# A change to a kernel

A Trainium2 kernel in raw Bass. Each change is traced through the code before it is run; then its result is given, and at the end why.

## The inputs

From the reference program:

~~~python
D_MODEL = 1024
BATCH = 1
SEQ = 512
DEPTH = 1
CHUNK = 64
N_MEM = 256
HEAD_DIM = 64
D_MIX = D_MODEL
FOX_HEADS = D_MIX // 2 // HEAD_DIM
CHK_HEADS = D_MIX // 2 // HEAD_DIM
D_FOX = FOX_HEADS * HEAD_DIM
D_CHK = CHK_HEADS * HEAD_DIM
LEFT_CHUNKS = 8
BAND = (LEFT_CHUNKS + 1) * CHUNK
MAX_REL = 128
N_REL = 2 * MAX_REL + 1
Q_BLOCK = 128
MEM_HEADS = 4
MEM_HEAD_DIM = D_MODEL // MEM_HEADS
D_FF = 4 * D_MODEL
EPS = 1e-6
D_IN = 3 * D_FOX + FOX_HEADS + 3 * D_CHK
D_MIX_2 = D_MODEL
ATT_HEADS = 8
ATT_KV_HEADS = 2
ATT_HEAD_DIM = 64
WINDOW = 128
ATT_BLOCK = 128
GLA_HEADS = 4
GLA_DK = 64
GLA_DV = 128
GLA_GATE_RANK = 16
GLA_TAU = 16.0
GLA_CHUNK = 64
PEER_HEADS = 8
PEER_QDIM = 256
N_KEYS = 128
N_EXPERTS = N_KEYS * N_KEYS
PEER_TOPK = 16
PEER_BLOCK = 128
NORM_EPS = 1e-6
ATT_Q_W = ATT_HEADS * ATT_HEAD_DIM
ATT_KV_W = ATT_KV_HEADS * ATT_HEAD_DIM
GLA_QK_W = GLA_HEADS * GLA_DK
GLA_V_W = GLA_HEADS * GLA_DV
IN_WIDTH = sum(IN_SIZES)
_drawn_inputs = setup_inputs
def setup_inputs(seed=0):
    out = dict(first_inputs(seed))
    for name, value in second_inputs(seed + 1).items():
        if name != "x":
            out[name + "_2"] = value
    return out
def setup_inputs(seed=0):
    import zlib
    import numpy as np
    out = dict(_drawn_inputs(seed))
    spreads = {}
    factors = {'b_ada_2': 6.126,
     'norm1_w_2': 8.0,
     'attn_sinks_2': 8.0,
     'gla_gate_bias_2': 8.0,
     'gla_norm_w_2': 8.0,
     'norm2_w_2': 8.0,
     'peer_wq_2': 7.655,
     'peer_subkeys_2': 7.643,
     'peer_u_2': 8.0,
     'peer_v_2': 7.606,
     'final_norm_w_2': 2.736}
    for name, (base, spread) in spreads.items():
        noise = np.random.default_rng([zlib.crc32(name.encode()), seed]).standard_normal(out[name].shape)
        drawn = base * np.exp(spread * noise) if base else spread * noise
        out[name] = __import__('jax').numpy.asarray(drawn.astype(out[name].dtype))
    for name, factor in factors.items():
        out[name] = (out[name] * factor).astype(out[name].dtype)
    return out
~~~

## The kernel

This version passes the check below. Parts that the changes do not touch are left out, as marked.

~~~python
import math
from contextlib import ExitStack
import numpy as np
import concourse.bass as bass
from concourse import mybir
F32 = mybir.dt.float32
F32R = mybir.dt.float32r
BF16 = mybir.dt.bfloat16
U32 = mybir.dt.uint32
ALU = mybir.AluOpType
ACT = mybir.ActivationFunctionType
AX = mybir.AxisListType
P = 128
TOK = 512
NB = TOK // P
D = 1024
KT = D // P
COLS = 512
HALF = 256
# ... lines 20 to 32 left out
GLA_HEADS = 4
# ... lines 34 to 36 left out
GLA_HALVES = [1, 2, 4, 8, 16, 32, 64, 128, 256]
# ... lines 38 to 52 left out
W_SLOTS = 3
# ... lines 54 to 83 left out
def build(nc, A, out):
    ctx = ExitStack()
    with ctx:
        def sb(name, shape, dt=F32):
            return ctx.enter_context(nc.sbuf_tensor(name, shape, dt))
        def sem(name):
            return ctx.enter_context(nc.semaphore(name))
        pair = [ctx.enter_context(nc.psum_tensor(f"bank{2 * i}_{2 * i + 1}", [P, 2 * COLS], F32)) for i in range(4)]
        bank = [pair[i // 2][:, i % 2 * COLS:(i % 2 + 1) * COLS] for i in range(8)]
        X = sb("x_res", [P, NB, D])
        XN = sb("x_norm", [P, NB, D])
        def below(*shapes):
            with ExitStack() as inner:
                return [inner.enter_context(nc.sbuf_tensor(name, shape, dt)) for name, shape, dt in shapes]
        HTH, = below(("h_T_high", [P, KT, TOK], F32R))
        HT = sb("h_T", [P, KT, TOK])
        HTL, = below(("h_T_low", [P, KT, TOK], F32R))
        GATE = sb("gate_rows", [P, 2, D])
        levelmask = sb("level_masks", [P, 8, P])
        FINROW = sb("final_gain_row", [P, D])
        WS, = below(("weights_split", [P, W_SLOTS, KT * COLS], F32R))
        W = sb("weights", [P, W_SLOTS, KT * COLS])
        _, WFL, WFH = below(("mixer_parts", [P, 14848], F32), ("w_forget_low", [P, KT * 72], F32R),
# ... lines 107 to 135 left out
        ssy = sb("gla_sum_sq", [P, NB, GLA_HEADS])
        rsy = sb("gla_rstd", [P, NB, GLA_HEADS])
        def area(lo, n, **dims):
            v = AREA[:, lo:lo + n]
# ... lines 140 to 144 left out
        cneg = AREA[:, 12544:12800].bitcast(BF16)
        cposh = [AREA[:, 12800 + 256 * i:13056 + 256 * i].bitcast(BF16) for i in range(2)]
        cnegh = [AREA[:, 13312 + 256 * i:13568 + 256 * i].bitcast(BF16) for i in range(2)]
        relb = area(13824, 2048, b=COLS)
        MX, memT = area(0, 2048, b=D), area(2048, 2048, b=MEM)
        mkT, mv, mqT = area(4096, 2048, b=MEM), area(6144, 2048, b=D), area(8192, 4096, b=TOK)
        aqT, akT, av = area(0, 2048, b=TOK), area(2048, 512), area(2560, 512, b=P)
        gqT, gkT = area(3072, 1024, b=TOK), area(4096, 1024, b=TOK)
        gv, gg = area(5120, 2048, b=COLS), area(7168, 2048, b=COLS)
        decay = area(9216, 1024, b=TOK)
        attd = area(10240, 2048, b=COLS)
        atto = area(12288, 3072, b=COLS)
        glrT = AREA[0:GLA_RANK, 15360:15872]
        wq = area(0, 16384, b=KT * COLS)
        pqT = W[:, 1, 0:2048].rearrange("p (a b) -> p a b", b=P)
        pqT12 = XN[:].rearrange("p a b -> p (a b)").rearrange("p (i b t) -> p i b t", i=16, b=2)
        pqT3 = area(0, 12 * P, b=P)
        pqT3a = GROW[:, 4 * P:8 * P].rearrange("p (a b) -> p a b", b=P)
        def query_T(b, i):
            if b == 0:
                return pqT[:, i, :]
            if b < 3:
                return pqT12[:, i, b - 1, :]
            return pqT3a[:, i, :] if i < 4 else pqT3[:, i - 4, :]
        subT = W[:, 1, 2048:4096].rearrange("p (a b) -> p a b", b=N_KEYS)
        left = NWROW[:].rearrange("p (a b) -> p a b", b=N_KEYS)
        prob, probT, biased = (SCR[:, lo:lo + n].rearrange("p (a b) -> p a b", b=COLS)
                               for lo, n in ((0, 2048), (2048, 1024), (3072, 1024)))
        def score_bank(u):
            return bank[(2, 7)[u % 2]] if u < U_CHK or u >= U_SWA else bank[(0, 1, 2, 7)[u % 4]]
        def turn_bank(b, i):
            return bank[(4, 2, 4, 6)[b] + i]
        def woven_proj(g):
            return G_CHK <= g < G_CHK + 12 or G_GQ <= g < G_OUT2
# ... lines 179 to 185 stand in the diff
            return bank[(6, 7, 4, 5)[b]]
# ... lines 187 to 192 stand in the diff
        gq2 = HT[:, 0:4, :].rearrange("p (a j) t -> p a j t", a=2)
        gk2 = HT[:, 4:8, :].rearrange("p (a j) t -> p a j t", a=2)
        def scr(lo, n, dt=None, **dims):
            v = SCR[:, lo:lo + n]
            v = v.bitcast(dt) if dt else v
            return v.rearrange("p (a b) -> p a b", **dims) if dims else v
        topv, topi = scr(0, 256, b=TOPK), scr(256, 256, U32, b=TOPK)
        topf, bestv = scr(512, 64, b=TOPK), scr(576, 128, b=TOPK)
        bestp, bestf, eid = scr(704, 32, U32, b=TOPK), scr(736, 32, b=TOPK), scr(768, 32, b=TOPK)
        gates, expert = [scr(lo, 128, b=TOPK) for lo in (800, 1872)], scr(928, 256, U32, b=SLOTS)
        hid, wgt = scr(1184, 128), scr(1312, 128)
        gsum, ginv = scr(1448, 8), scr(1456, 8)
        iota = scr(1480, CAND)
        cand, candl, cande = (scr(1536 + 2 * CAND * i, 2 * CAND, b=CAND) for i in range(3))
        uring = [W[:, 2 * (k // 4), D * (k % 4):D * (k % 4 + 1)] for k in range(RING)]
        vring = [AREA[:, lo:lo + D] for lo in (1536, 2560, 4096, 5120, 6144, 7168, 8192, 9216)]
        onehot = [t[:, 0:TOPK * CAND].rearrange("p (k c) -> p k c", c=CAND)
                  for t in (levelmask[:].rearrange("p a b -> p (a b)"), SCR[:, 2048:3072])]
        token, acc, rowsum = [pair[2 - b % 2] for b in range(NB)], pair[2], SCR[:, 3072:4096]
        wdiag = GROW[:, 0:4 * P].rearrange("p (a b) -> p a b", b=P)
        early = [XN[:, 0, :], GROW[:], FINROW[:], rowsum]
        def up_slot(b, r):
            return early[r % RING] if b == 0 and r < EARLY and r % RING < 4 else uring[r % RING]
        def at_pe(b, r):
            return b < NB - 1 or r < TAIL or r % 2 == 1
        summed = [(b, r) for b in range(NB) for r in range(SLOTS) if at_pe(b, r)]
        def turn_of(b, r):
            return (SLOTS * b + r) // RING
        x_landed = [sem(f"x_landed{b}") for b in range(NB)]
        consts_landed, c_landed, rows_landed = map(sem, ("consts_landed", "c_landed", "rows_landed"))
        row1_landed, row2_landed, row3_landed, mem_landed, mem_squared, sub_landed = map(sem, ("row1_landed", "row2_landed", "row3_landed", "mem_landed", "mem_squared", "sub_landed"))
        w_landed = [sem(f"w_landed{i}") for i in range(W_SLOTS)]
        ada_landed = [sem(f"ada_landed{i}") for i in range(3)]
# ... lines 226 to 240 left out
        fade_in, fade_out, gq_ready, gk_ready = map(sem, ("fade_in", "fade_out", "gq_ready", "gk_ready"))
        ga_done, ga_masked, ga_copied, ga_out = map(sem, ("ga_done", "ga_masked", "ga_copied", "ga_out"))
# ... lines 243 to 255 left out
        def columns(name, first, step=1):
            src = A[name].rearrange("i p c -> p i c")
            return [src[:, first:first + step + 1:step, lo:lo + KT * HALF // 2] for lo in (0, KT * HALF // 2)]
# ... lines 259 to 284 left out
        def _(sp):
# ... lines 286 to 295 left out
            for c in range(C_END):
# ... lines 297 to 299 left out
                to = W[:, c % W_SLOTS, 0:math.prod(shape[1:])]
                if len(shape) == 3:
                    to = to.rearrange("p (i c) -> p i c", c=shape[-1])
                sp.dma_start(to, chunks[c]).then_inc(w_landed[c % W_SLOTS], 16)
# ... lines 304 to 332 left out
            sp.wait_ge(gq_ready, len(GLA_HALVES))
# ... lines 334 to 352 left out
        def _(pool):
# ... lines 354 to 358 left out
            def split(c):
                raw, high, low = split_parts(c)
                pool.wait_ge(w_landed[c % W_SLOTS], 16 * (c // W_SLOTS + 1))
                link(pool.tensor_copy(high, raw))
                pool.tensor_tensor(low, raw, high.bitcast(F32), ALU.subtract).then_inc(w_split, 1)
# ... lines 364 to 369 left out
            link(pool.tensor_copy(WFH[:], wf))
            pool.tensor_tensor(WFL[:], wf, WFH[:].bitcast(F32), ALU.subtract).then_inc(f_split, 1)
            split(2)
            pool.memset(ones[:], 1.0)
            pool.memset(onesb[:], 1.0)
            pool.memset(headsel[:], 0.0)
            link(pool.memset(winb[:], 0.0))
            pool.wait_ge(ident_ready, 1)
            pool.tensor_copy(identb[:], ident[:])
            link(pool.affine_select(winb[:, P:2 * P], winb[:, P:2 * P], [[-1, P]], ALU.is_ge, NEG, 0, 1))
            link(pool.affine_select(winb[:, 0:P], winb[:, 0:P], [[1, P]], ALU.is_gt, NEG, 0, -1))
            for part in range(3):
                rows = headsel[32 * part:32 * part + HEADS, :]
                link(pool.affine_select(rows, rows, [[-1, HEADS]], ALU.not_equal, 1.0, 0, 1))
            pool.memset(cpos, 0.0)
            link(pool.memset(cneg, 0.0))
            pool.sem_inc(masks_ready, 1)
            for c in by_pool[3:]:
                if c == C_FF1 + 1:
                    pool.wait_ge(xn_ready, BLOCKS[N_FF] + 4)
                if c == C_IN2 + 2:
                    pool.wait_ge(x_ready, 3 * NB)
                split(c)
            pool.wait_ge(proj_done, G_OUT2)
            link(pool.memset(levelmask[:], 1.0))
            link(pool.tensor_copy(levelmask[:, 0, :], ident[:]))
            for n, m in enumerate(GLA_HALVES[:7]):
                g = levelmask[:, n + 1, :].rearrange("p (g r) -> p g r", r=2 * m)
                G = P // (2 * m)
                link(pool.affine_select(g, g, [[0, G], [1, 2 * m]], ALU.is_ge, 0.0, -m, 0))
                link(pool.affine_select(g, g, [[-2 * m, G], [0, 2 * m]], ALU.is_ge, 0.0, 0, 1))
                link(pool.affine_select(g, g, [[2 * m, G], [0, 2 * m]], ALU.is_ge, 0.0, m - 1, -1))
            pool.sem_inc(level_ready, 1)
            def keys(l):
# ... lines 404 to 410 stand in the diff
            pool.wait_ge(go_ready, NB)
            pool.iota(iota, [[1, CAND]], 0, 0, allow_small_or_imprecise_dtypes=True).then_inc(claimed, 1)
            def up_row(b, r):
                k, turn = r % RING, turn_of(b, r)
                if r % (SLOTS // QUARTERS) == 0:
                    pool.wait_ge(expert_ready, QUARTERS * b + r // (SLOTS // QUARTERS) + 1)
                if r == 4 and b == 0:
                    pool.wait_ge(proj_done, late("out", NB - 1, 0) + 1)
                if r == EARLY and b == 0:
                    pool.wait_ge(proj_done, late("out", NB - 1, 1) + 1)
                if turn > 0:
                    pool.wait_ge(u_free[k], turn)
                index = bass.IndirectOffsetOnAxis(ap=expert[:, b % 2, r:r + 1], axis=0)
                pool.indirect_dma_start(up_slot(b, r), None, A["peer_u"], index).then_inc(u_landed[k], 16)
            def down_row(b, r):
                k, turn = r % RING, turn_of(b, r)
                if turn == 0 and k in (0, 2, 6):
                    pool.wait_ge(proj_done, late("query", 1, (3, 7, 11)[(0, 2, 6).index(k)]) + 1)
                if turn > 0:
                    pool.wait_ge(v_free[k], turn)
                index = bass.IndirectOffsetOnAxis(ap=expert[:, b % 2, r:r + 1], axis=0)
                pool.indirect_dma_start(vring[k], None, A["peer_v"], index).then_inc(v_landed[k], 16)
            for n in range(NB * SLOTS + LAG):
                if n >= LAG:
                    down_row((n - LAG) // SLOTS, (n - LAG) % SLOTS)
                if n < NB * SLOTS:
                    up_row(n // SLOTS, n % SLOTS)
        @block.scalar
        def _(act):
            steps = [0]
            def link(ins):
                steps[0] += 1
                ins.then_inc(act_step, 1)
                act.wait_ge(act_step, steps[0])
# ... lines 445 to 459 left out
            def transposed(n, scale, bias=None):
                for k in range(KT):
# ... lines 462 to 468 left out
                    else:
                        ins = act.copy(high, src)
# ... lines 471 to 484 left out
            def evac(g, dst, rows=P, width=COLS, scale=1.0, lo=0):
                act.wait_ge(proj_done, g + 1)
                src = proj_bank(g)[0:rows, lo:lo + width]
                act.activation(dst, src, ACT.Copy, scale=scale).then_inc(proj_out, 1)
            def evac_post(s, first, following):
                for half in range(2):
                    for b in range(NB):
# ... lines 492 to 494 left out
                        to, t = XN[:, b, half * COLS:(half + 1) * COLS], psq[:, s, b, half:half + 1]
                        if s == 2:
                            act.wait_ge(ff_added, NB * half + b + 1)
                            act.activation(bank[NB * half + b][:], to, ACT.Square, accum_out=t).then_inc(proj_out, 1)
                        else:
                            src = bank[g % 4][:]
                            act.wait_ge(proj_done, g + 1)
                            link(act.copy(to, src))
# ... lines 503 to 525 left out
            def attention(lo, hi, woven=None):
                for u in range(lo, hi + 4):
                    v = u - 4
                    if v >= lo:
                        n = unit(v)[3]
                        act.wait_ge(pt_done, v + 1)
                        if v - 2 >= lo:
                            act.wait_ge(pv_done, v - 1)
                        act.copy(probT[:, v % 2, 0:n], bank[3 + v % 2][:, 0:n]).then_inc(pt_ready, 1)
                    if woven is not None:
                        woven(u)
                    if u < hi:
# ... lines 538 to 540 left out
                        if u - 4 >= lo:
# ... lines 542 to 623 left out
            for r in range(2):
# ... lines 625 to 629 left out
                if r == 0:
                    for i in range(2 * NB):
                        act.wait_ge(proj_done, G_FF2 + i + 1)
                        act.copy(XN[:, i % NB, (i // NB) * COLS:(i // NB + 1) * COLS], bank[i][:]).then_inc(proj_out, 1)
# ... lines 634 to 643 left out
            link(act.activation(fade[0], decay, ACT.Abs))
            link(act.activation(fade[0], fade[0], ACT.Exp, scale=-1.0))
            act.activation(fade[0], fade[0], ACT.Ln, bias=1.0).then_inc(z_log, 1)
            for b in range(NB):
                evac(G_AV + b, av[:, b, :], width=P, lo=P)
            def faded(l):
                if l < FADE_DVE:
                    act.wait_ge(fade_in, l + 1)
                    link(act.activation(fade[l], fade[l], ACT.Abs))
                else:
                    m = GLA_HALVES[l]
                    if l == 8:
                        act.wait_ge(gq_ready, 3)
                        act.wait_ge(gk_ready, 3)
                    for j in range(2):
                        for lo in range(0, TOK, 2 * m):
                            ins = act.activation(fade[l][:, j, lo:lo + 2 * m], decay[:, j, lo:lo + 2 * m], ACT.Abs, scale=-1.0,
                                                 bias=decay[:, j, lo + m - 1:lo + m])
                    link(ins)
                act.activation(fade[l], fade[l], ACT.Exp, scale=-1.0 / GLA_TAU).then_inc(fade_out, 1)
            def gate_projections(u):
                l = (u - U_SWA - 2) // 4
                if (u - U_SWA) % 4 == 2 and 0 <= l < FADE_SWA:
                    faded(l)
                n = (u - U_SWA) // 2 - 1
                if (u - U_SWA) % 2 == 0 and 0 <= n < 2:
                    evac(G_GQ + n, gqT[:, n, :], scale=HD ** -0.5)
                elif (u - U_SWA) % 2 == 0 and 2 <= n < 4:
                    evac(G_GQ + n, gkT[:, n - 2, :])
                elif (u - U_SWA) % 4 == 0 and U_SWA + 12 <= u <= U_SWA + 24:
                    b = (u - U_SWA) // 4 - 3
                    act.wait_ge(proj_done, G_GG + b + 1)
                    act.activation(gg[:, b, :], proj_bank(G_GG + b)[:], ACT.Silu).then_inc(proj_out, 1)
            attention(U_SWA, U_END, gate_projections)
            act.wait_ge(pv_done, U_END)
            def gate_row(i):
                for half in range(2):
                    act.wait_ge(gate_done, 2 * i + half + 1)
                    act.copy(GATE[:, i, half * COLS:(half + 1) * COLS], bank[6 + half][:]).then_inc(gate_ready, 1)
            def quadrants(l, b):
# ... lines 684 to 697 stand in the diff
            def go_root(b):
                act.wait_ge(go_ss, b + 1)
                act.activation(ssy[:, b, :], ssy[:, b, :], ACT.Sqrt, scale=1.0 / GLA_DV, bias=epsc[:]).then_inc(go_rms, 1)
            faded(5)
            gate_row(0)
            faded(6)
            gate_row(1)
            faded(7)
            faded(8)
            for l in (6, 7):
                for b in range(NB):
                    quadrants(l, b)
            act.wait_ge(gq_ready, 8)
            act.wait_ge(gk_ready, 8)
            go_square(0)
            cross(0)
            cross(1)
            go_root(0)
            cross(2)
            cross(3)
            go_square(1)
            def evac_late(kind, b, part=None):
                for i in part or range(16 if kind == "query" else 2):
                    g = late(kind, b, i)
                    half = slice(i * COLS, (i + 1) * COLS)
                    if kind == "mixed":
                        evac(g, HT[:, 4 * i:4 * i + 4, b * P:(b + 1) * P])
                    elif kind == "out":
                        evac(g, XN[:, b, half])
                    elif kind == "query":
                        if b == 0:
                            evac(g, query_T(b, i), width=P)
                        else:
                            act.wait_ge(proj_done, g + 1)
                            act.copy(query_T(NB - 1, i), bank[g % 4][:, 2 * P:3 * P])
                            act.copy(pqT12[:, i, :, :], bank[g % 4][:, 0:2 * P].rearrange("p (b t) -> p b t", b=2)).then_inc(proj_out, 1)
# ... lines 734 to 758 left out
            def sum_out(b):
# ... lines 760 to 762 left out
                for half in range(2):
                    act.copy(rowsum[:, half * COLS:(half + 1) * COLS], bank[half][:]).then_inc(acc_out, 1)
# ... lines 765 to 841 left out
        def _(pe):
# ... lines 843 to 850 left out
            def begin(g, at=None):
                if g >= 4:
                    pe.wait_ge(proj_out, g - 1 if woven_proj(g) else g - 3)
                return proj_bank(g) if at is None else bank[at]
# ... lines 855 to 864 left out
            def tile_T(c, g, x, lo, m, width, wait=None):
                w, ps = arrived(c), begin(g)
                for k in range(KT):
                    if wait is not None:
                        pe.wait_ge(ht_ready, wait + k + 1)
                    ins = three(ps[0:m, 0:width], [t[:, k * HALF + lo:k * HALF + lo + m] for t in w],
# ... lines 871 to 898 left out
            def attention(lo, hi, woven=None):
                def scores(u):
                    kind, h, b, n = unit(u)
                    ps = score_bank(u)[:, 0:n]
                    if kind in ("fox", "swa"):
                        if u - 2 >= lo:
                            pe.wait_ge(p_ready, u - 1)
                    elif u - 4 >= lo:
# ... lines 907 to 926 left out
                def turn(u):
                    n = unit(u)[3]
                    pe.wait_ge(p_ready, u + 1)
                    if u - 2 >= lo:
# ... lines 931 to 934 left out
                def mix(u):
                    kind, h, b, n = unit(u)
                    pe.wait_ge(pt_ready, u + 1)
                    if u - 2 >= lo:
# ... lines 939 to 951 left out
                for u in range(lo, hi + 4):
                    if u < hi:
                        scores(u)
                    if lo <= u - 3 < hi:
                        turn(u - 3)
                    if u - 4 >= lo:
# ... lines 958 to 987 left out
            def memory_keys(lo, hi):
                for j in range(lo, hi):
                    w, ps = plain_half(C_MK[j // 2]), begin(G_MK[j])[:, 0:MEM]
                    for k in range(KT):
                        if j == 0:
                            pe.wait_ge(ht_ready, KT * N_MEM + k + 1)
                        at = k * HALF + j % 2 * P
                        ins = pe.matmul(ps, w[:, at:at + P], memT[:, k, :], start=(k == 0), stop=(k == KT - 1))
# ... lines 996 to 1051 left out
            for r in range(2):
# ... lines 1053 to 1055 left out
                for n in range(2):
# ... lines 1057 to 1059 left out
                    for i, b in order:
                        k0 = KT // 2 * i
                        w = arrived(C_FF2 + C_ROUND * r + 4 * n + i)
                        at = NB * n + b
                        if i == 0:
                            begin(first + at)
                        for k in range(KT // 2):
                            ins = three(bank[at].rearrange("p (i c) -> p i c", i=2), [t[:, k0 + k, b * P:(b + 1) * P] for t in (FHH, FHL)],
# ... lines 1068 to 1109 left out
                elif (u - U_SWA) % 2 and n < 12:
                    tok_half(C_GG, G_GG, h, (n - 4) // 2, n % 2, NB)
            pe.wait_ge(z_log, 1)
            attention(U_SWA, U_END, gate_projections)
            def part(k, q, ki, qi, h):
                r = slice((h % 2) * HD, (h % 2 + 1) * HD)
                return k[r, h // 2, ki * P:(ki + 1) * P], q[r, h // 2, qi * P:(qi + 1) * P]
            def gate_row(i):
                pe.wait_ge(diag_ready, i + 1)
                if i == 1:
                    pe.wait_ge(gate_ready, 2)
                for half in range(2):
                    pe.matmul(bank[6 + half][:], ones[:], diag[i][:, half * COLS:(half + 1) * COLS],
                              start=True, stop=True).then_inc(gate_done, 1)
            def level_free(n):
                l, b = n // NB, n % NB
                if l == 0:
                    pe.wait_ge(ga_out, b + 1)
                elif l < MASKED_DVE:
                    pe.wait_ge(ga_masked, (l - 1) * NB + b + 1)
                else:
                    pe.wait_ge(ga_copied, (l - MASKED_DVE) * NB + b + 1)
            pe.wait_ge(proj_out, G_OUT2)
            pe.wait_ge(y_done, U_END)
            for n in range(8 * NB):
                l, b = n // NB, n % NB
                if l == 0:
                    kk, qq = gkT, gqT
                else:
                    kk, qq = gk2[:, (l - 1) % 2], gq2[:, (l - 1) % 2]
                    if b == 0:
                        pe.wait_ge(gq_ready, l)
                        pe.wait_ge(gk_ready, l)
                if n >= 3:
# ... lines 1144 to 1150 stand in the diff
            crossing = [(0, 1), (2, 3), (0, 2), (0, 3), (1, 2), (1, 3)]
            def cross(i):
                ki, qi = crossing[i]
                l = 8 if i < 2 else 9
                pe.wait_ge(gq_ready, l)
                pe.wait_ge(gk_ready, l)
                if i < 3:
                    level_free(8 * NB - 3 + (i + 1) % 3)
                else:
# ... lines 1160 to 1172 stand in the diff
            pe.wait_ge(gate_ready, 4)
            pe.wait_ge(ga_masked, (MASKED_DVE - 1) * NB)
            pe.wait_ge(ga_copied, NB + 1)
            mixed_values(0)
            for i in range(4):
                cross(i)
            pe.wait_ge(ga_out, NB + 1)
            mixed_values(1)
            def key_scores(b, q):
                pe.wait_ge(sub_landed, 16)
                pe.wait_ge(proj_out, late("query", min(b, 1), 4 * q + 3) + 1)
                if QUARTERS * b + q >= 2:
                    pe.wait_ge(top_done, QUARTERS * b + q - 1)
                for s in range(4):
                    ins = pe.matmul(bank[6 + q % 2][:, s * P:(s + 1) * P], query_T(b, 4 * q + s), subT[:, 4 * q + s, :],
                                    start=True, stop=True)
                ins.then_inc(sub_done, 1)
            def token_rows(b):
                if b == 0:
                    pe.wait_ge(go_ready, NB)
                for k in range(KT):
                    ins = pe.transpose(token[b][:, k * P:(k + 1) * P], HT[:, k, b * P:(b + 1) * P], ident[:])
                ins.then_inc(token_ready, 1)
            def add_rows(b):
                def turn(n, rows, first=False, last=False):
                    done = summed.index((b, rows[0]))
                    for i, r in enumerate(rows):
                        pe.wait_ge(wdiag_ready, n * len(rows) + (done + i + 1))
                        pe.wait_ge(v_landed[r % RING], n * 16 + 16 * (turn_of(b, r) + 1))
                        for half in range(2):
                            ins = pe.matmul(bank[half][:], wdiag[:, (done + i) % 4, :], vring[r % RING][:, half * COLS:(half + 1) * COLS],
                                            start=(first and i == 0), stop=(last and i == len(rows) - 1))
                        ins.then_inc(v_free[r % RING], 1)
                def turns(g, h):
# ... lines 1207 to 1230 left out
            def group(kind, b, i):
# ... lines 1232 to 1247 left out
                else:
# ... lines 1249 to 1251 left out
                    for k in range(KT):
                        at = k * COLS + (i % 4) * P
                        ins = pe.matmul(ps[:, 0:tokens.stop - tokens.start], wq[:, i // 4, at:at + P], HT[:, k, tokens],
# ... lines 1255 to 1260 left out
            pe.wait_ge(ga_out, NB + 2)
# ... lines 1262 to 1264 left out
            pe.wait_ge(ga_out, NB + 4)
# ... lines 1266 to 1268 left out
            pe.wait_ge(ga_out, NB + 5)
            mixed_values(2)
            pe.wait_ge(ga_out, NB + 6)
# ... lines 1272 to 1280 left out
        def _(dve):
# ... lines 1282 to 1290 left out
            def normed(n):
                for b in range(NB):
# ... lines 1293 to 1295 left out
                    dve.tensor_scalar(XN[:, b, :], X[:, b, :], rstd[:, i:i + 1], None, ALU.mult).then_inc(xn_ready, 1)
            def split(*cs):
                for c in cs:
                    raw, high, low = split_parts(c)
                    dve.wait_ge(w_landed[c % W_SLOTS], 16 * (c // W_SLOTS + 1))
                    link(dve.tensor_copy(high, raw))
                    dve.tensor_tensor(low, raw, high.bitcast(F32), ALU.subtract).then_inc(w_split_v, 1)
            def split_T(n, scale=None):
                for k in range(KT):
# ... lines 1305 to 1308 left out
                    else:
                        ins = dve.scalar_tensor_tensor(out=low, in0=src, scalar=scale[:, k:k + 1], in1=high.bitcast(F32),
                                                       op0=ALU.mult, op1=ALU.subtract)
                    ins.then_inc(ht_ready, 1)
            def add_rounds(n, b):
                to = XN[:, b, n * COLS:(n + 1) * COLS]
                dve.wait_ge(proj_done, G_FF2 + G_ROUND + NB * n + b + 1)
                dve.tensor_tensor(to, to, bank[NB * n + b][:], ALU.add).then_inc(ff_added, 1)
            def split_pair(p):
                for k in range(KT):
# ... lines 1319 to 1321 left out
                    dve.scalar_tensor_tensor(out=low, in0=bank[4 + j % 4][:, 0:2 * P], scalar=gcol[:, GC_FF, k:k + 1],
                                             in1=high.bitcast(F32), op0=ALU.mult, op1=ALU.subtract).then_inc(ht_ready, 1)
            def normed_late(b):
# ... lines 1325 to 1327 left out
                dve.tensor_scalar(XN[:, b, :], X[:, b, :], rstd[:, i:i + 1], None, ALU.mult).then_inc(xn_ready, 1)
# ... lines 1329 to 1335 left out
            def add_post(s, landed, value, following):
                dve.wait_ge(landed, value)
                for b in range(NB):
# ... lines 1339 to 1345 left out
                    link(dve.scalar_tensor_tensor(out=XN[:, b, :], in0=XN[:, b, :], scalar=prstd[:, s, b:b + 1],
                                                  in1=GROW[:], op0=ALU.mult, op1=ALU.mult))
# ... lines 1348 to 1362 left out
            def head_decays(h):
                dve.tensor_scalar(cposh[h % 2][0:72, :], cpos[0:72, :], headsel[0:72, h:h + 1], None, ALU.mult)
                dve.tensor_scalar(cnegh[h % 2][0:72, :], cneg[0:72, :], headsel[0:72, h:h + 1], None, ALU.mult).then_inc(head_ready, 1)
            def attention(lo, hi, woven=None):
                for u in range(lo, hi + 4):
                    if woven is not None:
                        woven(u)
                    if u < hi:
# ... lines 1371 to 1373 left out
                        if kind == "chk":
# ... lines 1375 to 1377 left out
                            if u - 2 >= lo:
# ... lines 1379 to 1381 left out
                            dve.tensor_scalar(mx, mx, -1.0, None, ALU.mult).then_inc(mx_ready, 1)
                        elif kind == "swa":
                            link(dve.tensor_reduce(mx, src, AX.X, ALU.max))
                            dve.tensor_scalar(mx, mx, sinks[:, h:h + 1], -1.0, ALU.max, ALU.mult).then_inc(mx_ready, 1)
# ... lines 1386 to 1390 left out
                    if v >= lo:
# ... lines 1392 to 1398 left out
                        at = h * w + (COLS if kind == "chk" else 0)
                        dve.tensor_scalar(XN[:, b, at:at + w], bank[5 + v % 2][:, 0:w], rinv[:, v:v + 1], None,
                                          ALU.mult).then_inc(y_done, 1)
# ... lines 1402 to 1404 left out
            def modulate(r):
                dve.wait_ge(ada_landed[r % 3], 16 * (r // 3 + 1))
                dve.tensor_tensor_reduce(out=ada[:, r % 3, :], in0=ada[:, r % 3, :], in1=crow, scale=1.0, scalar=0.0,
                                         op0=ALU.mult, op1=ALU.add, accum_out=mod[:, r:r + 1]).then_inc(ada_used, 1)
# ... lines 1409 to 1415 left out
            link(dve.tensor_tensor_scan(fc, fe, fz, 0.0, ALU.mult, ALU.add))
            for part in range(3):
# ... lines 1418 to 1421 left out
                dve.tensor_scalar(cneg[rows, :], low[rows, :], -1.0, None, ALU.mult)
# ... lines 1423 to 1430 left out
            def norm_y(b, half):
# ... lines 1432 to 1435 left out
                return dve.tensor_scalar(y, y, rstd[:, i:i + 1], None, ALU.mult)
            attention(U_FOX, U_MEM, chunk_splits)
            for b in range(MB):
# ... lines 1439 to 1441 left out
                dve.tensor_scalar(MX[:, b, :], MX[:, b, :], rstd[:, i:i + 1], None, ALU.mult).then_inc(xn_ready, 1)
# ... lines 1443 to 1454 left out
            for i in range(2 * C_ROUND):
# ... lines 1456 to 1464 left out
                        add_rounds(0, b)
                if C_FF1 + i + 3 < C_IN2:
                    split(C_FF1 + i + 3)
                if i == 0:
                    dve.wait_ge(c_ready, 1)
                if i < 24:
                    modulate(2 * i)
                    modulate(2 * i + 1)
                elif i == 24:
                    dve.wait_ge(ada_used, 48)
                    link(dve.tensor_tensor(mod[:], mod[:], bada[:], ALU.add))
                    for n, (scale, gc) in enumerate(((8, GC_ATT2), (32, GC_PEER))):
                        dve.scalar_tensor_tensor(out=scol[:, n, :], in0=mod[:, scale:scale + KT], scalar=1.0, in1=gcol[:, gc, :],
                                                 op0=ALU.add, op1=ALU.mult)
            add_post(2, row2_landed, 16, N_ATT2)
            split(C_IN2 + 3, C_IN2 + 4, C_IN2 + 5)
            dve.wait_ge(z_log, 1)
            link(dve.scalar_tensor_tensor(out=decay, in0=decay, scalar=0.0, in1=fade[0], op0=ALU.min, op1=ALU.subtract))
            link(dve.memset(fade[1][:, 0, :], 1.0))
            for j in range(2):
                dve.tensor_tensor_scan(fade[0][:, j, :], fade[1][:, 0, :], decay[:, j, :], 0.0, ALU.mult, ALU.add).then_inc(decay_ready, 1)
            dve.wait_ge(decay_ready, 2)
            link(dve.tensor_copy(decay, fade[0]))
            split(C_IN2 + 8)
            dve.wait_ge(rows_landed, 80)
            def fading(l):
                m = GLA_HALVES[l]
                src = decay.rearrange("p j (g r) -> p j g r", r=2 * m)
                dst = fade[l].rearrange("p j (g r) -> p j g r", r=2 * m)
                for j in range(2):
                    ins = dve.tensor_tensor(dst[:, j], src[:, j], src[:, j, :, m - 1:m].broadcast_to(src[:, j].shape), ALU.subtract)
                ins.then_inc(fade_in, 1)
            def queries(l):
# ... lines 1498 to 1504 stand in the diff
                    fading(l)
                if u in (U_SWA + 29, U_SWA + 31):
                    dve.wait_ge(proj_done, G_OUT2)
                    queries((u - U_SWA - 29) // 2)
                if u in (U_SWA + 20, U_SWA + 27):
                    i = (u - U_SWA - 20) // 7
                    for k in range(KT):
                        at = 16 + 24 * i + k
                        ins = dve.tensor_scalar(diag[i][:, k * P:(k + 1) * P], ident[:], mod[:, at:at + 1], None, ALU.mult)
                    ins.then_inc(diag_ready, 1)
                if (u - U_SWA) % 4 == 2 and U_SWA + 18 <= u <= U_SWA + 30:
                    b = (u - U_SWA - 18) // 4
                    dve.wait_ge(proj_out, G_GG + b + 1)
                    dve.tensor_tensor(gg[:, b, :], gg[:, b, :], NWROW[:], ALU.mult).then_inc(gg_ready, 1)
            attention(U_SWA, U_END, gate_rows)
            dve.wait_ge(level_ready, 1)
            for n in range(MASKED_DVE * NB):
                l, b = n // NB, n % NB
                if b == 0 and l >= 2:
                    queries(l)
# ... lines 1525 to 1538 stand in the diff
            dve.wait_ge(gg_ready, NB)
            def mixer_norm(b):
                dve.wait_ge(go_sq, b + 1)
                dve.tensor_reduce(ssy[:, b, :], masked[:, b, :].rearrange("p (h e) -> p h e", h=GLA_HEADS), AX.X, ALU.add).then_inc(go_ss, 1)
                dve.wait_ge(go_rms, b + 1)
                link(dve.reciprocal(rsy[:, b, :], ssy[:, b, :]))
                for h in range(GLA_HEADS):
                    s = slice(h * GLA_DV, (h + 1) * GLA_DV)
                    ins = dve.scalar_tensor_tensor(out=XN[:, b, COLS + h * GLA_DV:COLS + (h + 1) * GLA_DV], in0=value_bank(b)[:, s],
                                                   scalar=rsy[:, b, h:h + 1], in1=gg[:, b, s], op0=ALU.mult, op1=ALU.mult)
                ins.then_inc(go_ready, 1)
            def add_mixed(b):
                dve.wait_ge(proj_out, late("out", b, 1) + 1)
                link(dve.tensor_tensor(XN[:, b, :], XN[:, b, :], GATE[:, 0, :], ALU.mult))
                dve.tensor_tensor(X[:, b, :], X[:, b, :], XN[:, b, :], ALU.add).then_inc(x_ready, 1)
            mixer_norm(0)
            mixer_norm(1)
            add_mixed(0)
            reciprocal_root(N_PEER, 0)
            mixer_norm(2)
            mixer_norm(3)
            def best_half(vals, pos, src, rest, n):
                for i in range(n):
                    ins = dve.max(vals[:, i, 0:8], src(i))
                link(ins)
                for i in range(n):
                    dve.max_index(pos[:, i, 0:8], vals[:, i, 0:8], src(i))
                    ins = dve.match_replace(rest[:, i, :], vals[:, i, 0:8], src(i), -3e38)
                return ins
            def other_half(vals, pos, rest, n):
                for i in range(n):
                    ins = dve.max(vals[:, i, 8:16], rest[:, i, :])
                link(ins)
                for i in range(n):
                    ins = dve.max_index(pos[:, i, 8:16], vals[:, i, 8:16], rest[:, i, :])
                return ins
            def sums(dst, first, second):
                off = 0
                for a0, na, nb in CAND_PARTS:
                    for h in range(2) if na > 1 else (slice(0, 2),):
                        if na > 1:
                            shape = [P, na, nb]
                            to = dst[:, h, off:off + na * nb].rearrange("p (a b) -> p a b", b=nb)
                            ins = dve.tensor_tensor(to, first[:, h, a0:a0 + na, None].broadcast_to(shape),
                                                    second[:, h, None, 0:nb].broadcast_to(shape), ALU.add)
                        else:
                            ins = dve.tensor_tensor(dst[:, :, off:off + nb], second[:, :, 0:nb],
                                                    first[:, :, a0:a0 + 1].broadcast_to([P, 2, nb]), ALU.add)
# ... lines 1587 to 1590 left out
            def pick(b, q, step):
# ... lines 1592 to 1598 left out
                elif step == 2:
                    sums(cand, halves_v[:, 0, hs], halves_v[:, 1, hs])
                    link(dve.tensor_copy(topf, topi[:, ls, :]))
                    link(dve.tensor_scalar(halves_i[:, 0], halves_i[:, 0], float(N_KEYS), None, ALU.mult))
# ... lines 1603 to 1606 left out
                else:
# ... lines 1608 to 1611 left out
                    for i in range(2):
                        ins = dve.tensor_tensor(onehot[i], iota[:, None, :].broadcast_to(shape),
                                                bestf[:, i, :, None].broadcast_to(shape), ALU.is_equal)
                    link(ins)
                    for i in range(2):
                        ins = dve.tensor_tensor(onehot[i], onehot[i], cande[:, i, None, :].broadcast_to(shape), ALU.mult)
# ... lines 1618 to 1623 left out
                    dve.tensor_tensor(gates[b % 2][:, hs], bestv[:, hs], bestv[:, hs, 0:1].broadcast_to([P, 2, TOPK]), ALU.subtract).then_inc(gate_in, 1)
            def hidden(b, r):
                k, turn = r % RING, turn_of(b, r)
                dve.wait_ge(u_landed[k], 16 * (turn + 1))
                dve.tensor_tensor_reduce(out=up_slot(b, r), in0=up_slot(b, r), in1=token[b][:], scale=1.0, scalar=0.0,
                                         op0=ALU.mult, op1=ALU.add, accum_out=hid[:, r:r + 1]).then_inc(u_free[k], 1)
# ... lines 1630 to 1632 left out
            def normalise(b, q):
# ... lines 1634 to 1637 left out
                dve.tensor_tensor(g, g, ginv[:, 0:2, None].broadcast_to([P, 2, TOPK]), ALU.mult)
            def weights(b, h):
# ... lines 1640 to 1643 left out
                dve.tensor_tensor(wgt[:, cols], hid[:, cols], gates[b % 2][:, h, :], ALU.mult).then_inc(wgt_ready, 1)
            def weighted(r, before, last):
# ... lines 1646 to 1649 left out
                dve.scalar_tensor_tensor(out=rowsum if last else acc[:], in0=vring[k], scalar=wgt[:, r:r + 1],
                                         in1=acc[:], op0=ALU.mult, op1=ALU.add).then_inc(v_free[k], 1)
            def add_experts(b):
                dve.wait_ge(acc_out, 2 * b + 2)
                link(dve.tensor_tensor(rowsum, rowsum, GATE[:, 1, :], ALU.mult))
                dve.tensor_tensor(X[:, b, :], X[:, b, :], rowsum, ALU.add).then_inc(fin_x, 1)
            def final_norm(b):
# ... lines 1657 to 1659 left out
                dve.scalar_tensor_tensor(out=X[:, b, :], in0=X[:, b, :], scalar=rstd[:, 30 + b:31 + b], in1=FINROW[:],
                                         op0=ALU.mult, op1=ALU.mult).then_inc(fin_ready, 1)
# ... lines 1662 to 1724 left out
            for half in range(2):
                cols = slice(half * COLS, (half + 1) * COLS)
                link(dve.tensor_tensor(rowsum[:, cols], rowsum[:, cols], pair[0][:, cols], ALU.add))
                link(dve.tensor_tensor(rowsum[:, cols], rowsum[:, cols], GATE[:, 1, cols], ALU.mult))
# ... lines 1729 to 1733 left out
            for half in range(2):
                cols = slice(half * COLS, (half + 1) * COLS)
                dve.scalar_tensor_tensor(out=X[:, NB - 1, cols], in0=X[:, NB - 1, cols], scalar=rstd[:, i:i + 1], in1=FINROW[:, cols],
                                         op0=ALU.mult, op1=ALU.mult).then_inc(fin_ready, 1)
# ... lines 1738 to 1795 left out
~~~

## The check

Each version is built for the chip and then run in the instruction-level simulator with its race detector on. The run must end, and the outputs must be finite and agree with the reference within bounds. A version can fail by a data race, a semaphore race, a deadlock, NaN or inf, wrong values, a read of memory that it has not written, or a refusal by the build. The simulator fills memory that was never written with NaN and refuses most reads of bytes that still belong to an earlier tile.

## Change 1, to the kernel above

~~~diff
--- before.py
+++ after.py
@@ -179,7 +179,7 @@
         def proj_bank(g):
             return bank[g % 2] if woven_proj(g) else bank[g % 4]
         def level_scores(n):
-            return pair[n % 3].rearrange("p (r c) -> p r c", r=2)[:, :, 0:2 * P]
+            return pair[n % 3].rearrange("p (i c) -> p i c", i=GLA_HEADS)[:, :, 0:P]
         def cross_scores(i):
             return level_scores((0, 1, 2, 0, 2, 1)[i])
         def value_bank(b):
@@ -187,6 +187,11 @@
         ada = SCR[:, 0:3072].rearrange("p (a b) -> p a b", b=D)
         crow = SCR[:, 3072:4096]
         diag = [GROW[:], SCR[:, 3072:4096]]
+        def level_half(t, l, half):
+            m = GLA_HALVES[l]
+            return t.rearrange("p j (g r) -> p j g r", r=2 * m)[:, :, :, half * m:(half + 1) * m]
+        def level_place(h):
+            return 2 * (h % 2) + h // 2
         fade = [atto[:, 2 * i:2 * i + 2, :] for i in range(3)] + [XN[:, 2 * i:2 * i + 2, COLS:D] for i in range(2)]
         fade += [SCR[:, 1024 * i:1024 * (i + 1)].rearrange("p (j t) -> p j t", j=2) for i in range(3)] + [fade[2]]
         masked = SCR[:, 2048:4096].rearrange("p (a b) -> p a b", b=COLS)
@@ -404,7 +409,10 @@
                 pool.wait_ge(fade_out, l + 1)
                 if l >= 2:
                     pool.wait_ge(ga_done, NB * l)
-                pool.tensor_tensor(gk2[:, l % 2], gkT, fade[l], ALU.mult).then_inc(gk_ready, 1)
+                to, keys, fades = (level_half(t, l, 0) for t in (gk2[:, l % 2], gkT, fade[l]))
+                for j in range(2):
+                    ins = pool.tensor_tensor(to[:, j], keys[:, j], fades[:, j], ALU.mult)
+                ins.then_inc(gk_ready, 1)
             for l in range(len(GLA_HALVES)):
                 keys(l)
             pool.wait_ge(y_done, U_END)
@@ -684,14 +692,14 @@
                 m = GLA_HALVES[l - 1]
                 act.wait_ge(ga_masked, (MASKED_DVE - 1) * NB)
                 act.wait_ge(ga_done, NB * l + b + 1)
-                src = level_scores(NB * l + b).rearrange("p r (h t) -> p r h t", h=2)
-                to = attd[:, b, :].rearrange("p (r h t) -> p r h t", r=2, h=2)
+                src = level_scores(NB * l + b)
+                to = attd[:, b, :].rearrange("p (i t) -> p i t", i=GLA_HEADS)
                 for lo in range(0, P, 2 * m):
-                    ins = act.copy(to[lo:lo + m, :, :, lo + m:lo + 2 * m], src[lo:lo + m, :, :, lo + m:lo + 2 * m])
+                    ins = act.copy(to[lo:lo + m, :, lo + m:lo + 2 * m], src[lo:lo + m, :, lo + m:lo + 2 * m])
                 ins.then_inc(ga_copied, 1)
             def cross(i):
                 act.wait_ge(ga_done, NB * 8 + i + 1)
-                act.copy(atto[:, i, :].rearrange("p (r c) -> p r c", r=2), cross_scores(i)).then_inc(ga_out, 1)
+                act.copy(atto[:, i, :].rearrange("p (i c) -> p i c", i=GLA_HEADS), cross_scores(i)).then_inc(ga_out, 1)
             def go_square(b):
                 act.wait_ge(go_done, b + 1)
                 act.activation(masked[:, b, :], value_bank(b)[:], ACT.Square).then_inc(go_sq, 1)
@@ -1144,7 +1152,7 @@
                     level_free(n - 3)
                 for h in range(GLA_HEADS):
                     k, q = part(kk, qq, b, b, h)
-                    ins = pe.matmul(level_scores(n)[:, h % 2, (h // 2) * P:(h // 2 + 1) * P], k, q, start=True, stop=True)
+                    ins = pe.matmul(level_scores(n)[:, level_place(h), :], k, q, start=True, stop=True)
                 ins.then_inc(ga_done, 1)
                 if n in (7, 11):
                     gate_row((n - 7) // 4)
@@ -1160,13 +1168,13 @@
                     pe.wait_ge(ga_out, NB + (1, 3, 2)[i - 3])
                 for h in range(GLA_HEADS):
                     k, q = part(gk2[:, (l - 1) % 2], gq2[:, (l - 1) % 2], ki, qi, h)
-                    ins = pe.matmul(cross_scores(i)[:, h % 2, (h // 2) * P:(h // 2 + 1) * P], k, q, start=True, stop=True)
+                    ins = pe.matmul(cross_scores(i)[:, level_place(h), :], k, q, start=True, stop=True)
                 ins.then_inc(ga_done, 1)
             def mixed_values(b):
                 for h in range(GLA_HEADS):
                     for j in range(b + 1):
                         a = attd[:, b, :] if j == b else atto[:, crossing.index((j, b)), :]
-                        at = 2 * (h % 2) + h // 2
+                        at = level_place(h)
                         ins = pe.matmul(value_bank(b)[:, h * P:(h + 1) * P], a[:, at * P:(at + 1) * P],
                                         gv[:, j, h * GLA_DV:(h + 1) * GLA_DV], start=(j == 0), stop=(j == b))
                 ins.then_inc(go_done, 1)
@@ -1498,7 +1506,10 @@
                 dve.wait_ge(fade_out, l + 1)
                 if l >= 2:
                     dve.wait_ge(ga_done, NB * l)
-                dve.tensor_tensor(gq2[:, l % 2], gqT, fade[l], ALU.mult).then_inc(gq_ready, 1)
+                to, queries_in, fades = (level_half(t, l, 1) for t in (gq2[:, l % 2], gqT, fade[l]))
+                for j in range(2):
+                    ins = dve.tensor_tensor(to[:, j], queries_in[:, j], fades[:, j], ALU.mult)
+                ins.then_inc(gq_ready, 1)
             def gate_rows(u):
                 l = (u - U_SWA - 1) // 4
                 if (u - U_SWA) % 4 == 1 and l < FADE_SWA:
@@ -1525,14 +1536,11 @@
                 if n == 2:
                     fading(5)
                 dve.wait_ge(ga_done, n + 1)
-                mask = levelmask[:, l:l + 1, :]
-                for r in range(2):
-                    to = attd[:, b, 2 * P * r:2 * P * (r + 1)].rearrange("p (h t) -> p h t", h=2)
-                    src = level_scores(n)[:, r, :].rearrange("p (h t) -> p h t", h=2)
-                    if l == 0:
-                        ins = dve.tensor_tensor(to, src, mask.broadcast_to([P, 2, P]), ALU.mult)
-                    else:
-                        ins = dve.copy_predicated(to, mask.bitcast(U32).broadcast_to([P, 2, P]), src)
+                mask, to = levelmask[:, l:l + 1, :], attd[:, b, :].rearrange("p (i t) -> p i t", i=GLA_HEADS)
+                if l == 0:
+                    ins = dve.tensor_tensor(to, level_scores(n), mask.broadcast_to([P, GLA_HEADS, P]), ALU.mult)
+                else:
+                    ins = dve.copy_predicated(to, mask.bitcast(U32).broadcast_to([P, GLA_HEADS, P]), level_scores(n))
                 ins.then_inc(ga_out if l == 0 else ga_masked, 1)
             for l in (6, 7, 8):
                 queries(l)
~~~

### Trace

1. The hunks, in order.
 - `level_scores(n)`: `pair[n % 3]` viewed as [P, 4, 256], columns 0:128 of each, in place of [P, 2, 512] with columns 0:256. Banks 0 to 5.
 - New helpers `level_half` and `level_place`.
 - Pool `keys(l)`: writes the lower half of each 2m group of `gk2[:, l % 2]`, two instructions, one `gk_ready`.
 - ACT `quadrants` and `cross`: new views of `attd`, `atto` and the score pair.
 - PE level and cross matmuls: output at `level_place(h)`; `mixed_values` takes `at` from it.
 - DVE `queries(l)`: writes the upper half of each group, two instructions, one `gq_ready`.
 - DVE mask loop: one instruction over [P, 4, P] in place of two over [P, 2, P].

2. Score placement. `level_place` gives h=0→0, h=1→2, h=2→1, h=3→3. Place i starts at fp32 column 256·i of the pair: 0, 256, 512, 768. Places 0 and 1 lie in the first bank, 2 and 3 in the second, each 128 columns, so no output crosses a 2 KiB bank. `part` takes rows 0:64 for even h and 64:128 for odd h. Do two row tiles meet in one bank? Even h goes to the first bank and odd h to the second, so the row-tile condition in the Trainium skill's PSUM page holds.

3. Every matmul has `start=True`, and two share each bank. h=2 clears the bits of the bank holding h=0's result, but that page says only bits are cleared, not data, and h=0's group is finished. The data at columns 0:128 stays.

4. Are the newly covered columns 256:384 and 768:896 of a pair still in use elsewhere? Before the first level PE waits `proj_out` ≥ `G_OUT2` and `y_done` ≥ `U_END`, so projection and attention results in banks 0 to 5 have been evacuated. `gate_row` uses banks 6 and 7. At n=3 PE reuses pair 0 after `level_free(0)`, `ga_out` ≥ 1. At n=31 it reuses pair 1 after `level_free(28)`: l=7, whose `ga_copied` comes from the last ACT copy. `mixed_values(2)` takes bank 4 after `ga_out` ≥ NB + 5, when the copy of cross 4 out of pair 2 is done. The late groups' lines are left out. Those printed use whole banks or columns overlapping the old footprint, and nothing printed puts a live result in the free columns.

5. Consumers. `attd[:, b, :]` is split `(i t)` with 128 columns per i, so place i lands at 128·i. The old layout put h%2=r, h//2=c at 256·r + 128·c = 128·(2r+c), the same place. `mixed_values` reads `at * P` with `at = 2*(h%2)+h//2`. The layout agrees for `attd` and for `atto`, where `cross` copies 4 × 128 into 512 columns.

6. Mask loop. `mask` is [P, 1, P], broadcast to [P, 4, P]; `to` and `level_scores(n)` have the same shape. Each instruction has only one PSUM tensor input, which VectorE allows, and it spans two banks. The Trainium skill's advanced page says that one instruction may read several PSUM banks. The wait `ga_done` ≥ n+1 precedes it, and one increment follows per n, as before: after l=0 `ga_out` = 4, afterwards `ga_masked` rises once per n. PE cannot write that pair before this increment, so no bank collision opens.

7. `level_half`. `gk2[:, l % 2]`, `gkT` and `fade[l]` are all [P, 2, 512], `fade[3]` and `fade[4]` with row step 1024. With l=0, m=1: [P, 2, 256, 2], half 0 is `0:1`, each j a [P, 256, 1] operand. With l=4, m=16: 16 groups of 16. With l=8, m=256: one group of 256. All are fp32 SBUF operands starting at partition 0, legal on Pool and DVE with no quadrant mismatch. The local name `keys` inside `keys(l)` shadows only within the call; the outer loop's function survives.

8. One increment over two instructions. Does `gk_ready` cover j=0? The increment sits on j=1. The Trainium skill calls Pool strict FIFO per Q7; each core finishes its share of j=0 before j=1, and j=1's completion needs every core. The two instructions touch different j, so neither reads the other's output. On DVE the pipe is strict FIFO as well, and the instruction carrying the increment is last. Counts stay one per level: `gq_ready` and `gk_ready` reach 9, which meets the waits of 8 and 9, and `len(GLA_HALVES)` in the SP stream.

9. Are the needed elements written? Level l in the PE loop uses index l-1. The Pool mask for n has three selects: r ≥ m on the query column; key p ≥ 2m·g; p ≤ 2m·g + m-1. It keeps keys in the lower half and queries in the upper half of the same group. For l=1, m=1, query column 1 and key 0 are kept: `keys(0)` wrote even columns and `queries(0)` odd ones. For l=4, m=8, keys 0:8 and queries 8:16 agree. `quadrants` for l=6, m=32 reads keys 0:32 and 64:96 with queries 32:64 and 96:128; for l=7, m=64, keys 0:64 and queries 64:128. Both match the written halves.

10. Cross pairs. Index 7, m=128: pairs (0,1) and (2,3) take key blocks 0 and 2, the lower halves of 256-token groups, and query blocks 1 and 3, the upper ones. Index 8, m=256: keys 0, 1 and queries 2, 3. Blocks that `cross` copies unmasked are therefore wholly fresh, so no stale value reaches `atto`.

11. The matmuls still read all 128 columns of both operands, so the unwritten halves are read too. What is in them? At l=1 and l=2 it is the earlier content of `HT`; from l=3 it also includes products left two levels before, for example m=1 keys at even columns under an m=4 write. `HTH` is allocated at `HT`'s address, and the last normalisation before this phase fills the transposed high part for all KT tiles, finite values that the projections consumed. The exact destination line is left out. The bytes are therefore old and defined as far as printed code shows, though probably written under `HTH` rather than `HT`. Raw allocation gives both names the same address, and no release is issued between them.

12. Does stale data leave the scores? At l ≥ 1 `copy_predicated` transfers only elements with a nonzero mask, and ACT copies only its quadrant. A product multiplied by zero would carry a NaN, but only level 0 multiplies, and it uses the fully written `gkT` and `gqT`. Each kept score depends on one key column and one query column, both fresh.

13. Is a stale read racing a write? The earlier writers of `HT` are ordered with PE through `ht_ready` and its projections. `keys(l)` and `queries(l)` for l ≥ 2 wait `ga_done` ≥ NB·l, so level l-1's matmuls on that slot have finished: at l=2 the wait is 8, covering n=4 to 7. At l=8 it is 32, covering n up to 31. The unwritten halves have no writer in that window. Buffers `fade[l]` are read only in part, but their reuse still waits on the same ready counts.

14. The riskiest new access is the PE read of the unwritten halves of `gk2` and `gq2` at levels 1 and 2. It closes on the earlier fill of the transposed activations and on `copy_predicated(to, mask...)` with a mask selecting exactly lower keys and upper queries. The remaining doubt is the unseen destination of that fill. Placement, masks, counts and bank use all agree, so the forecast is a pass.

Verdict before the run: it passes the check (chance of passing: 84 in 100).

### Result

The version read memory that it had not written, or went out of bounds.

~~~text
RuntimeError: Attempt to read data for sbuf tensor h_T (id: 9) accessed memory that's potentially conflicting with
  - h_T_high (line 97, 
~~~

## Trying a fix

The message is cut after its first conflict. It names a read through `h_T` (id 9) of bytes that still belong to `h_T_high`; line 97 is the `return` in `below` that allocates it. `gq2` and `gk2` are views of `HT`. Change 1 makes `keys(0)` and `keys(1)` write only half 0 and `queries(0)` and `queries(1)` only half 1 of each group. `part` still hands PE all 128 columns, so the first two levels read columns whose last writes likely went through `HTH`. The mask acts after that read. Finite old bytes, the argument of step 11, do not make it legal. A repair can write both slots wholly through `HT` before their first reads. Full products for l < 2 do so in both functions, without extra memsets or ordering; later levels can keep half writes.

~~~diff
--- before.py
+++ after.py
@@ -410,4 +410,7 @@
                 if l >= 2:
                     pool.wait_ge(ga_done, NB * l)
+                if l < 2:
+                    pool.tensor_tensor(gk2[:, l % 2], gkT, fade[l], ALU.mult).then_inc(gk_ready, 1)
+                    return
                 to, keys, fades = (level_half(t, l, 0) for t in (gk2[:, l % 2], gkT, fade[l]))
                 for j in range(2):
@@ -1507,4 +1510,7 @@
                 if l >= 2:
                     dve.wait_ge(ga_done, NB * l)
+                if l < 2:
+                    dve.tensor_tensor(gq2[:, l % 2], gqT, fade[l], ALU.mult).then_inc(gq_ready, 1)
+                    return
                 to, queries_in, fades = (level_half(t, l, 1) for t in (gq2[:, l % 2], gqT, fade[l]))
                 for j in range(2):
~~~

Slots 0 and 1 of `gk2` and `gq2` are wholly written through `HT` by the same instructions as in the passing kernel. From l = 2 the untouched halves hold finite products of the level two before, and the masks or quadrants discard what they yield. Each call still adds one increment, so all counts stand. The remaining risk is a second fault that this read hid, perhaps in the two-bank mask read or the partly rewritten slots. Chance of passing: 88 in 100.

The patched version passed the check.

The run confirms that writing both slots in full once through `h_T` cures the refused read; the patched version was not run on a chip. It adds no wait and gives up the half-width writes for l = 0 and 1, two of nine levels. The message names `h_T_high` as the conflicting tensor; the lines that filled those bytes are left out. The try's statement that from l = 2 the untouched halves hold products "of the level two before" is too narrow: at l = 4, key columns 16:20 of `gk2[:, 0]` hold products of l = 2, while columns 20:24 still hold those of l = 0. All of them are products written through `HT`. By the printed code the masks and quadrants already discarded the stale columns, so the kept scores are the same with and without the patch, and the patch only quiets the check. The two hunks were run only together, so neither is proven alone.

## Why change 1 failed

The check supplies the rule: most reads of bytes that still belong to another tensor are refused, here even where both names share an address and the result is discarded later. Before the change, the full-slot products in `keys(l)` and `queries(l)` protected the level matmuls. On a chip the unused columns would hold old values, and by the code the mask of `copy_predicated` and the quadrant copies keep only fresh keys and queries, so only the checker objects (not run on a chip).

The trace in hindsight. Step 11 went wrong. It found the read and the alias, wrote that the bytes were "probably written under `HTH` rather than `HT`", and closed on "Raw allocation gives both names the same address, and no release is issued between them." It assumed that a shared address makes the bytes readable under either name. The check says that the simulator refuses most reads of bytes that still belong to an earlier tile, and `below(...)` creates a distinct tensor in front of `sb("h_T", ...)`.

Step 14 repeated the closure and called the fill's destination the remaining doubt; a fill under any name other than `h_T` leaves the read refused. Step 12's selection argument bears on the values, not on the permission to read.

To carry over. When a write is narrowed to part of a buffer that shares its address with another named tensor, compare the full extent of every read with what was last written under that same name. A later mask over the result does not excuse the read.
